# A change to a kernel

A Trainium2 kernel in Tile. Each change is traced through the code before it is run; then its result is given, and at the end why.

## The inputs

From the reference program:

~~~python
D_MODEL = 1024
BATCH = 1
SEQ = 128
DEPTH = 1
DEC_BATCH = 1
DEC_SEQ = 1024
PAST_LEN = 128
GRID_W = 64
HEAD_DIM = 64
ATTN_WIDTH = D_MODEL // 2
N_Q_HEADS = ATTN_WIDTH // HEAD_DIM
N_KV_HEADS = N_Q_HEADS // 4
KV_GROUP = N_Q_HEADS // N_KV_HEADS
AXIS_DIM = HEAD_DIM // 2
ROPE_THETA = 10000.0
ATTN_SCALE = HEAD_DIM ** -0.5
Q_BLOCK = 128
MLSTM_WIDTH = D_MODEL - ATTN_WIDTH
MLSTM_HEADS = 4
MLSTM_DK = MLSTM_WIDTH // MLSTM_HEADS
MLSTM_DV = MLSTM_DK
CHUNK = 128
D_FF = -(-8 * D_MODEL // (3 * 256)) * 256
EPS = 1e-6
F32 = jnp.float32
SPLIT_WIDTHS = [N_Q_HEADS * HEAD_DIM, N_KV_HEADS * HEAD_DIM, N_KV_HEADS * HEAD_DIM,
                MLSTM_WIDTH, MLSTM_WIDTH, MLSTM_WIDTH, MLSTM_WIDTH, 4 * MLSTM_HEADS]
N_IN = sum(SPLIT_WIDTHS)
SPLIT_POINTS = [int(v) for v in np.cumsum(SPLIT_WIDTHS)[:-1]]
kernel_name = 'hybrid_gqa_mlstm_diffusion_step'
_drawn_inputs = setup_inputs
def setup_inputs(seed: int = 0) -> dict:
    key = jax.random.key(seed)
    ks = jax.random.split(key, 24)
    nrm = lambda k, shape, s=1.0: jax.random.normal(k, shape, F32) * s
    base_gate = jnp.array([0.0, 1.0, 0.0, 1.0], F32)[:, None] * jnp.linspace(3.0, 6.0, MLSTM_HEADS, dtype=F32)[None, :]
    return {
        'x_prompt': nrm(ks[0], (BATCH, SEQ, D_MODEL)),
        'x_sample': nrm(ks[1], (DEC_BATCH, DEC_SEQ, D_MODEL)),
        'cache_k': nrm(ks[2], (DEC_BATCH, DEPTH, PAST_LEN, N_KV_HEADS, HEAD_DIM)),
        'cache_v': nrm(ks[3], (DEC_BATCH, DEPTH, PAST_LEN, N_KV_HEADS, HEAD_DIM)),
        'state_C': nrm(ks[4], (DEC_BATCH, DEPTH, 2, MLSTM_HEADS, MLSTM_DK, MLSTM_DV), 0.1),
        'state_n': nrm(ks[5], (DEC_BATCH, DEPTH, 2, MLSTM_HEADS, MLSTM_DK), 0.1),
        'state_m': nrm(ks[6], (DEC_BATCH, DEPTH, 2, MLSTM_HEADS), 0.5),
        'c': nrm(ks[7], (DEC_BATCH, D_MODEL)),
        'c_ctx': nrm(ks[8], (D_MODEL,)),
        'w_ada': nrm(ks[9], (DEPTH, D_MODEL, 6 * D_MODEL), 0.5 * D_MODEL ** -0.5),
        'b_ada': nrm(ks[10], (DEPTH, 6 * D_MODEL), 0.02),
        'norm1_w': 1.0 + nrm(ks[11], (DEPTH, D_MODEL), 0.05),
        'w_in': nrm(ks[12], (DEPTH, D_MODEL, N_IN), D_MODEL ** -0.5),
        'gate_bias': base_gate + nrm(ks[13], (DEPTH, 4, MLSTM_HEADS), 0.1),
        'q_norm_w': 1.0 + nrm(ks[14], (DEPTH, HEAD_DIM), 0.05),
        'k_norm_w': 1.0 + nrm(ks[15], (DEPTH, HEAD_DIM), 0.05),
        'mlstm_norm_w': 1.0 + nrm(ks[16], (DEPTH, MLSTM_WIDTH), 0.05),
        'w_out': nrm(ks[17], (DEPTH, D_MODEL, D_MODEL), D_MODEL ** -0.5),
        'norm2_w': 1.0 + nrm(ks[18], (DEPTH, D_MODEL), 0.05),
        'w_gu': nrm(ks[19], (DEPTH, D_MODEL, 2 * D_FF), D_MODEL ** -0.5),
        'w_down': nrm(ks[20], (DEPTH, D_FF, D_MODEL), D_FF ** -0.5),
        'final_norm_w': 1.0 + nrm(ks[21], (D_MODEL,), 0.05),
    }
def setup_inputs(seed=0):
    import zlib
    import numpy as np
    out = dict(_drawn_inputs(seed))
    spreads = {}
    factors = {'cache_k': 8.0,
     'cache_v': 8.0,
     'state_C': 8.0,
     'state_n': 8.0,
     'state_m': 8.0,
     'q_norm_w': 8.0,
     'mlstm_norm_w': 8.0,
     'norm2_w': 3.832}
    for name, (base, spread) in spreads.items():
        noise = np.random.default_rng([zlib.crc32(name.encode()), seed]).standard_normal(out[name].shape)
        drawn = base * np.exp(spread * noise) if base else spread * noise
        out[name] = __import__('jax').numpy.asarray(drawn.astype(out[name].dtype))
    for name, factor in factors.items():
        out[name] = (out[name] * factor).astype(out[name].dtype)
    return out
~~~

## The kernel

This version passes the check below. Parts that the changes do not touch are left out, as marked.

~~~python
import math
from contextlib import ExitStack
import concourse.bass as bass
import concourse.tile as tile
from concourse import mybir
from concourse._compat import with_exitstack
F32 = mybir.dt.float32
F32R = mybir.dt.float32r
F16 = mybir.dt.float16
BF16 = mybir.dt.bfloat16
I32 = mybir.dt.int32
AF = mybir.ActivationFunctionType
ALU = mybir.AluOpType
AX = mybir.AxisListType
PSUM = bass.MemoryType.PSUM
DRAM = bass.MemoryType.DRAM
P = 128
D = 1024
KD = D // P
NB = 9
NBL = 8
TOK = NB * P
NQ = 8
NKV = 2
HD = 64
NH = 4
N_IN = 2832
D_FF = 2816
NF = D_FF // P
EPS = 1e-6
CB = 3
NCH = NB // CB
CT = CB * P
GROUPS = [(0, 6), (6, 6), (12, 5), (17, 5)]
LAST = [(0, 6), (6, 6), (12, 6), (18, 4)]
PAIRS = [(0, 1), (2, 3), (4,), (5, 6), (7, 8)]
@with_exitstack
def hybrid_step(ctx: ExitStack, tc: tile.TileContext, I: dict, O: dict):
    nc = tc.nc
    mm = nc.tensor.matmul
# ... lines 41 to 43 left out
    dma = nc.sync.dma_start
    uid = [0]
    def nm(s):
        uid[0] += 1
        return f"{s}_{uid[0]}"
    def weave(main, side, n_main, n_side):
        due = 0.0
        for _ in main:
            due += n_side / n_main
            while due >= 1.0:
                next(side, None)
                due -= 1.0
    def emit(gen):
        for _ in gen:
            pass
    def chain(*gens):
        for g in gens:
            yield from g
    def xrow(b):
        if b == 0:
            return I["x_prompt"][0]
        return I["x_sample"][0, (b - 1) * P : b * P, :]
    def yrow(b):
        if b == 0:
            return O["y_prompt"][0]
        return O["y_sample"][0, (b - 1) * P : b * P, :]
    w_ada = I["w_ada"][0]
    w_in = I["w_in"][0]
    w_out = I["w_out"][0]
    w_gu = I["w_gu"][0]
    w_down = I["w_down"][0]
    cp = ctx.enter_context(tc.tile_pool(name="cp", bufs=1))
    wp = ctx.enter_context(tc.tile_pool(name="wp", bufs=1))
    drp = ctx.enter_context(tc.tile_pool(name="drp", bufs=1, space=DRAM))
    pB = ctx.enter_context(tc.tile_pool(name="pB", bufs=4, space=PSUM))
    def bank():
        return pB.tile([P, 512], F32, name=nm("mm"), tag="mm")
    q_d = [drp.tile([P, 512], F32, name=f"q_d{b}") for b in range(NB)]
    hm_d = drp.tile([TOK, 512], F32, name="hm_d")
    g_d = drp.tile([2, 2, D], F32, name="g_d")
    ident = cp.tile([P, P], F32, name="ident")
    dma(ident, I["k_ident"])
    def transpose(out, in_, n=P):
        nc.tensor.transpose(out, in_, ident[:n, :n])
    def bc(ap, axis, shape):
        return ap.unsqueeze(axis).to_broadcast(shape)
    def rsqrt(tp, ss, n, inv):
        v = tp.tile([P, 24], F32, name=nm("rv"), tag="rv", bufs=2)[:, :n]
        y = tp.tile([P, 24], F32, name=nm("ry"), tag="ry", bufs=2)[:, :n]
        t = tp.tile([P, 24], F32, name=nm("rt"), tag="rt", bufs=2)[:, :n]
        h = tp.tile([P, 24], I32, name=nm("rh"), tag="rh", bufs=2)[:, :n]
        dve.tensor_scalar(out=v, in0=ss, scalar1=inv, scalar2=EPS, op0=ALU.mult, op1=ALU.add)
        dve.tensor_scalar(out=h, in0=v.bitcast(I32), scalar1=1, scalar2=None, op0=ALU.logical_shift_right)
        dve.tensor_scalar(out=y.bitcast(I32), in0=h, scalar1=-1, scalar2=0x5F3759DF, op0=ALU.mult, op1=ALU.add)
        for _ in range(3):
            dve.tensor_tensor(out=t, in0=y, in1=y, op=ALU.mult)
            dve.scalar_tensor_tensor(out=t, in0=t, scalar=-0.5, in1=v, op0=ALU.mult, op1=ALU.mult)
            dve.scalar_tensor_tensor(out=y, in0=t, scalar=1.5, in1=y, op0=ALU.add, op1=ALU.mult)
        return y
    def sub(out, full, hi, eng):
        (dve if eng == "dve" else pool).tensor_tensor(out=out, in0=full, in1=hi, op=ALU.subtract)
    lo_count = [0]
    def load_piece(srcs, shape, dve_every=3):
        a, b = shape
        n = a * b
        def view(t):
            return t[:, :n].rearrange("p (a b) -> p a b", b=b)
        raw = wp.tile([P, 1024], F32, name=nm("raw"), tag="raw", bufs=2)
        hi = wp.tile([P, 1024], F32R, name=nm("whi"), tag="whi", bufs=5)
        lo = wp.tile([P, 1024], F32R, name=nm("wlo"), tag="wlo", bufs=5)
        for part, ap_ in srcs:
            dma(part(view(raw)), ap_)
        nc.scalar.copy(hi[:, :n], raw[:, :n])
        lo_count[0] += 1
        sub(lo[:, :n], raw[:, :n], hi[:, :n].bitcast(F32), "dve" if lo_count[0] % dve_every == 0 else "pool")
        return view(hi), view(lo)
    full_view = lambda v: v
    scale1 = cp.tile([P, KD, 2], F32, name="scale1")
    shift1 = cp.tile([P, KD, 2], F32, name="shift1")
    scale2 = cp.tile([P, KD, 2], F32, name="scale2")
    shift2 = cp.tile([P, KD, 2], F32, name="shift2")
    sil = cp.tile([P, KD, 2], F32, name="sil")
    bcol = cp.tile([P, 48], F32, name="bcol")
    ncol = cp.tile([P, 16], F32, name="ncol")
    vsc = cp.tile([P, 4], F32, name="vsc")
    es_a = ExitStack()
    pA = es_a.enter_context(tc.tile_pool(name="pA", bufs=4, space=PSUM))
    def bankA():
        return pA.tile([P, 512], F32, name=nm("wi"), tag="wi")
    es1 = ExitStack()
    gp = es1.enter_context(tc.tile_pool(name="gp", bufs=1))
    QT = gp.tile([P, 4, P], F32, name="QT")
    NM3 = gp.tile([P, 2, P], BF16, name="NM3")
    decb = gp.tile([P, P], F32, name="decb")
    maskb = gp.tile([P, 2, P], BF16, name="maskb")
    identb = gp.tile([P, P], BF16, name="identb")
    selb = gp.tile([P, 36], BF16, name="selb")
    es0 = ExitStack()
    p0 = es0.enter_context(tc.tile_pool(name="p0", bufs=1))
    es_w = ExitStack()
    awp = es_w.enter_context(tc.tile_pool(name="awp", bufs=1, side="right"))
    crow = p0.tile([16, P], F32, name="crow")
    nc.scalar.dma_start(crow[0:8, :], I["c_ctx"].rearrange("(k p) -> k p", p=P))
    nc.scalar.dma_start(crow[8:16, :], I["c"][0].rearrange("(k p) -> k p", p=P))
    brow = p0.tile([48, P], F32, name="brow")
    nc.scalar.dma_start(brow, I["b_ada"][0].rearrange("(k p) -> k p", p=P))
    nrow = p0.tile([16, P], F32, name="nrow")
# ... lines 151 to 153 left out
    for n in range(2):
        for k in range(KD):
            aw = awp.tile([P, D], F32, name=f"aw0_{n}_{k}")
# ... lines 157 to 159 left out
    for b in range(NB):
        x_t = p0.tile([P, D], F32, name=f"x{b}")
        dma(x_t, xrow(b))
        xs.append(x_t)
    ps = bank()
    transpose(ps[:, 0:16], crow, 16)
    cT = p0.tile([P, 16], F32, name="cT")
    dve.tensor_copy(cT, ps[:, 0:16])
    ps = bank()
# ... lines 169 to 172 left out
    thc = p0.tile([P, 16], F32, name="thc")
# ... lines 174 to 178 left out
    def cols_from_rows(out, n, j, r2):
        ps = bank()
        for k in range(4):
            transpose(ps[:, 2 * k : 2 * k + 2], r2[:, k * P : (k + 1) * P], 2)
        dve.tensor_tensor(out=out[:, 4 * j : 4 * j + 4, :], in0=ps[:, 0:8].rearrange("p (k c) -> p k c", c=2),
                          in1=bc(bcol[:, n * KD + 4 * j : n * KD + 4 * j + 4], 2, [P, 4, 2]), op=ALU.add)
    def finish_scale(out, w0):
        dve.tensor_scalar(out=out, in0=out, scalar1=1.0, scalar2=None, op0=ALU.add)
        dve.tensor_tensor(out=out, in0=out, in1=bc(ncol[:, w0 : w0 + KD], 2, [P, KD, 2]), op=ALU.mult)
    for n, out in ((0, shift1), (1, scale1)):
        banks = [bankA(), bankA()]
        for k in range(KD):
            for j in range(2):
                mm(banks[j][0:2, :], sil[:, k, :], ada_w[n][k][:, j * 512 : (j + 1) * 512], start=(k == 0), stop=(k == KD - 1))
        for j in range(2):
            r2 = p0.tile([2, 512], F32, name=nm("r20"), tag="r20", bufs=2)
            dve.tensor_copy(r2, banks[j][0:2, :])
            cols_from_rows(out, n, j, r2)
    finish_scale(scale1, 0)
    es_w.close()
    es_h = ExitStack()
    hp = es_h.enter_context(tc.tile_pool(name="hp", bufs=1, side="right"))
    hTh = [hp.tile([P, KD, CT], F32R, name=f"hTh{c}") for c in range(NCH)]
    hTl = [hp.tile([P, KD, CT], F32R, name=f"hTl{c}") for c in range(NCH)]
    kvp = es_h.enter_context(tc.tile_pool(name="kvp", bufs=1, side="right"))
    kall = kvp.tile([P, 10, NKV, HD], F32, name="kall")
    vall = kvp.tile([P, 10, NKV, HD], F32, name="vall")
    G = kvp.tile([P, 2, P], F32, name="G")
    gbias = kvp.tile([P, 16], F32, name="gbias")
    for c in range(NCH):
        ssx = p0.tile([P, CB], F32, name=f"ssx{c}")
        for i in range(CB):
            jk = p0.tile([P, D], BF16, name=nm("jk"), tag="jk", bufs=2)
            act(jk, xs[c * CB + i], AF.Square, accum_out=ssx[:, i : i + 1])
        rs = rsqrt(p0, ssx, CB, 1.0 / D)
        for i in range(CB):
            b = c * CB + i
            cnd = 0 if b == 0 else 1
            act(xs[b], xs[b], AF.Copy, scale=rs[:, i : i + 1])
            for half in range(2):
# ... lines 219 to 222 left out
                full = p0.tile([P, 4, P], F32, name=nm("full"), tag="full", bufs=3)
# ... lines 224 to 236 left out
    ones2 = cp.tile([P, 2, 2], F32R, name="ones2")
    onesf = cp.tile([P, 2, 2], F32, name="onesf")
# ... lines 239 to 242 left out
    def ada_rest(adp):
        def a2(dt=F32):
            return adp.tile([P, 512], dt, name=nm("a2"), tag="a2", bufs=5)
        for n in (2, 3, 4, 5):
            for j in range(2):
                accs = [adp.tile([P, 512], F32, name=nm("acc"), tag=f"acc{c}", bufs=1) for c in range(2)]
# ... lines 249 to 272 left out
                if n in (3, 4):
                    dve.tensor_copy(r2, ps[0:2, :])
                    cols_from_rows(shift2 if n == 3 else scale2, n, j, r2)
                else:
                    b2 = a2()[0:2, :]
                    dma(b2, I["b_ada"][0:1, lo : lo + 512].to_broadcast([2, 512]))
                    dve.tensor_tensor(out=r2, in0=ps[0:2, :], in1=b2, op=ALU.add)
                    if n == 5:
                        dve.tensor_scalar(out=r2, in0=r2, scalar1=0.5, scalar2=None, op0=ALU.mult)
                    dma(g_d[0 if n == 2 else 1, :, j * 512 : (j + 1) * 512], r2)
            if n == 4:
                finish_scale(scale2, KD)
            yield
    def linear_tok(pieces, c0, n, evac):
        for grp in PAIRS:
            banks = [bankA() for _ in grp]
            for k in range(KD):
                wh, wl = pieces[k // 2]
                for ps, b in zip(banks, grp):
                    c, i = divmod(b, CB)
                    sl = slice(i * P, (i + 1) * P)
                    ah, al = hTh[c][:, k, sl], hTl[c][:, k, sl]
                    mm(ps[:, :n], ah, wh[:, k % 2, c0 : c0 + n], start=(k == 0), stop=False)
                    mm(ps[:, :n], ah, wl[:, k % 2, c0 : c0 + n], start=False, stop=False)
                    mm(ps[:, :n], al, wh[:, k % 2, c0 : c0 + n], start=False, stop=(k == KD - 1))
                yield
            for ps, b in zip(banks, grp):
                evac(b, ps)
    dma(kall[:, 8], I["cache_k"][0, 0])
# ... lines 302 to 307 left out
        rows = w_in[2 * j * P : (2 * j + 2) * P, :].rearrange("(a p) n -> p a n", p=P)
# ... lines 309 to 312 left out
    def evac_kvg(b, ps):
        bi = 9 if b == 0 else b - 1
        nc.scalar.copy(kall[:, bi], ps[:, 0:128].rearrange("p (h d) -> p h d", d=HD))
        nc.scalar.copy(vall[:, bi], ps[:, 128:256].rearrange("p (h d) -> p h d", d=HD))
        dve.tensor_tensor(
            out=Gv[:, :, :, 4 * b : 4 * b + 4],
            in0=ps[:, 256:272].rearrange("p (d t h) -> p d t h", d=2, t=2),
            in1=gbias.rearrange("p (d t h) -> p d t h", d=2, t=2), op=ALU.add)
    emit(linear_tok(kvg, 0, 272, evac_kvg))
    def gate_work(mlp):
        def g1(name, dt=F32, rows=P):
            return mlp.tile([P, P + 1], dt, name=name, tag="cs", bufs=18)[0:rows, 0:P]
# ... lines 325 to 337 left out
        ps = bank()
# ... lines 339 to 366 left out
        for _ in range(10):
            yield
        ps = bank()
# ... lines 370 to 380 left out
        def blk(t, d, lo, hi):
            return t[:, d * 64 + 4 * lo : d * 64 + 4 * hi]
        def blkh(t, d, h):
            v = t[:, d * 64 : d * 64 + 36].rearrange("p (b h) -> p b h", h=4)[:, 1:9, h]
            return v if d == 0 else v[:, ::-1]
# ... lines 386 to 402 left out
        for _ in range(8):
            yield
        ps = bank()
# ... lines 406 to 414 left out
        NM = g1("NM")
# ... lines 416 to 429 left out
        for _ in range(6):
            yield
        ps = bank()
# ... lines 433 to 435 left out
        yield
    def square_pieces(src):
        return [load_piece([(full_view, src[2 * j * P : (2 * j + 2) * P, :].rearrange("(a p) n -> p a n", p=P))], (2, 512))
                for j in range(4)]
    def norm_rope(qp, cc, ss, x, nb, nh, w, rb):
        skip = nb - (rb[1] - rb[0])
        n = nb * nh
        sq = qp.tile([P, 1024], F32, name=nm("nr0"), tag="nr0", bufs=1)[:, 0 : n * HD].rearrange("p (h d) -> p h d", d=HD)
        xf = x.rearrange("p b h d -> p (b h) d")
        act(sq, xf, AF.Square)
        ssum = qp.tile([P, 20], F32, name=nm("nrs"), tag="nrs", bufs=2)[:, :n]
# ... lines 447 to 452 left out
        t2 = qp.tile([P, 1024], F32, name=nm("nr1"), tag="nr0", bufs=1)[:, 0 : n * HD].rearrange("p (b h d) -> p b h d", b=nb, d=HD)
# ... lines 454 to 466 left out
    def k_work(qp, cc, ss, kw):
# ... lines 468 to 474 left out
        qone = qp.tile([1, P], F32, name="qone")
        dve.memset(qone, 1.0)
        vm = qp.tile([P, 4], F32, name="vm")
        dve.tensor_reduce(out=vm[:, 0:1], in_=vall, axis=AX.XYZ, op=ALU.max, apply_absolute_value=True)
        for _ in range(3):
            yield
        ps = bank()
        transpose(ps[0:1, 0:P], vm[:, 0:1])
        v1 = qp.tile([1, 4], F32, name="v1")
        dve.tensor_reduce(out=v1[:, 0:1], in_=ps[0:1, 0:P], axis=AX.X, op=ALU.max)
        dve.tensor_scalar(out=v1[:, 0:1], in0=v1[:, 0:1], scalar1=2.0 ** -80, scalar2=None, op0=ALU.max)
        dve.tensor_scalar(out=v1[:, 1:2].bitcast(I32), in0=v1[:, 0:1].bitcast(I32), scalar1=0x7F800000, scalar2=None, op0=ALU.bitwise_and)
        dve.tensor_scalar(out=v1[:, 2:3].bitcast(I32), in0=v1[:, 1:2].bitcast(I32), scalar1=-1, scalar2=268 * 2 ** 23, op0=ALU.mult, op1=ALU.add)
        dve.tensor_scalar(out=v1[:, 3:4], in0=v1[:, 1:2], scalar1=2.0 ** -28, scalar2=None, op0=ALU.mult)
        for _ in range(4):
            yield
        ps = bank()
        mm(ps[:, 0:2], qone, v1[:, 2:4], start=True, stop=True)
        dve.tensor_copy(vsc[:, 0:2], ps[:, 0:2])
        yield
    def evac_q(qp, cc, ss, qw):
        held = {}
        def evac(b, ps):
            grp = next(g for g in PAIRS if b in g)
            if b == grp[0]:
                held["t"] = qp.tile([P, 2, NQ, HD], F32, name=nm("qraw"), tag="qraw", bufs=2)
            qr = held["t"]
            nc.scalar.copy(qr[:, b - grp[0]], ps.rearrange("p (h d) -> p h d", d=HD))
            if b == grp[-1]:
                nb = len(grp)
                norm_rope(qp, cc, ss, qr[:, 0:nb], nb, NQ, qw, (max(grp[0], 1) - 1, grp[-1]))
                for i, bb in enumerate(grp):
                    dma(q_d[bb], qr[:, i].rearrange("p h d -> p (h d)"))
        return evac
    mlp = es1.enter_context(tc.tile_pool(name="mlp", bufs=1))
    mwh = mlp.tile([P, 512], F32, name="mwh")
    dma(mwh, I["mlstm_norm_w"][0:1, :].to_broadcast([P, 512]))
    dve.tensor_scalar(out=mwh, in0=mwh, scalar1=0.5, scalar2=None, op0=ALU.mult)
    def qcol(i, d, b, h):
        c = d * 64 + b * 4 + h
        return QT[:, i, c : c + 1]
    MB = 9
    def head_pieces(h):
        pieces = []
        for j in range(4):
            rows = w_in[2 * j * P : (2 * j + 2) * P, 768:2816].rearrange("(a p) (t g n) -> p a t g n", p=P, t=4, g=NH)
            pieces.append(load_piece(
                [((lambda v, a=a: v[:, a, :].rearrange("p (t n) -> p t n", t=4)), rows[:, a, :, h, :]) for a in range(2)],
                (2, 512)))
        return pieces
    def head_project(h, st):
        pieces = head_pieces(h)
        st["q"] = [None] * NCH
        st["b"] = [None] * NB
        def evac(b, ps):
            kt = mlp.tile([P, P], F32, name=nm("kt"), tag="kt", bufs=MB)
            act(kt, ps[:, 0:P], AF.Copy, scale=P ** -0.5)
            va = mlp.tile([P, P + 1], F32, name=nm("va"), tag="va", bufs=MB)
            dve.tensor_copy(va[:, 0:P], ps[:, P : 2 * P])
            pool.memset(va[:, P : P + 1], 1.0)
            th = mlp.tile([P, P], F32, name=nm("th"), tag="th", bufs=2)
            act(th, ps[:, 2 * P : 3 * P], AF.Tanh, scale=0.5)
            so = mlp.tile([P, P], F32, name=nm("so"), tag="so", bufs=MB)
            dve.scalar_tensor_tensor(out=so, in0=th, scalar=1.0, in1=mwh[:, h * P : (h + 1) * P], op0=ALU.add, op1=ALU.mult)
            pt = bank()
            transpose(pt[:, 0:P], kt)
            kT = mlp.tile([P, P], F32, name=nm("kT"), tag="kT", bufs=MB)
            nc.scalar.copy(kT, pt[:, 0:P])
            st["b"][b] = (kT, kt, va, so)
        def q_group(cs):
# ... lines 545 to 552 left out
            for ps, c in zip(banks, cs):
                qT = mlp.tile([P, CT], F32, name=nm("qT"), tag="qTm", bufs=2 * NCH)
# ... lines 555 to 559 left out
    def head_mlstm(h, st):
        blocks = st["b"]
        states = {}
        for d in range(2):
            order = list(range(1, NB)) if d == 0 else list(range(NBL, 0, -1))
            c0 = mlp.tile([P, P + 1], F32, name=nm("cs"), tag="cs", bufs=18)
# ... lines 566 to 568 left out
            def weighted(b):
                wv = mlp.tile([P, P + 1], F32, name=nm("wv"), tag="wv", bufs=2)
                pool.tensor_scalar(out=wv, in0=blocks[b][2], scalar1=qcol(1, d, b, h), scalar2=None, op0=ALU.mult)
                return wv
# ... lines 573 to 575 left out
            for j, b in enumerate(seq):
# ... lines 577 to 581 left out
                cn = mlp.tile([P, P + 1], F32, name=nm("cs"), tag="cs", bufs=18)
# ... lines 583 to 592 left out
        hm = mlp.tile([P, NB, P], F32, name=nm("hm"), tag="hm", bufs=1)
        ssh = mlp.tile([P, NB], F32, name=nm("ssh"), tag="ssh", bufs=1)
        def weights(b):
# ... lines 596 to 601 left out
            dt = mlp.tile([P, 2, P], F32, name=nm("dt"), tag="dt", bufs=2)
            for d in range(2):
                act(dt[:, d], pd[:, (d + 1) * P : (d + 2) * P], AF.Exp, bias=qcol(0, d, b, h))
            sd = mlp.tile([P, 2, P], F32, name=nm("sd"), tag="sd", bufs=2)
# ... lines 606 to 609 left out
        for b in range(NB):
            qTb, sd = ahead.pop(0)
            _, _, va, so = blocks[b]
            nu = mlp.tile([P, 2, P + 1], F32, name=nm("nu"), tag="nu", bufs=2)
# ... lines 614 to 616 left out
            if b > 0:
# ... lines 618 to 620 left out
                it = mlp.tile([P, 2, P + 1], F32, name=nm("it"), tag="it", bufs=1)
# ... lines 622 to 632 left out
            dn = mlp.tile([P, 2], F32, name=nm("dn"), tag="dn", bufs=3)
# ... lines 634 to 641 left out
            jk = mlp.tile([P, P], BF16, name=nm("jkh"), tag="jkh", bufs=1)
# ... lines 643 to 649 left out
    def beside(*sides):
        due = [0.0] * len(sides)
        while True:
            for i, (g, rate) in enumerate(sides):
                due[i] += rate
                while due[i] >= 1.0:
                    next(g, None)
                    due[i] -= 1.0
            yield
    es_r = ExitStack()
    ada = ada_rest(es_r.enter_context(tc.tile_pool(name="adp", bufs=1, side="right")))
# ... lines 661 to 664 left out
    scan = head_mlstm(0, sts[0])
    weave(head_project(1, sts[1]), beside((scan, 1.1), (ada, 0.4)), 56, 56)
    emit(scan)
    scan = head_mlstm(1, sts[1])
# ... lines 669 to 672 left out
    es_r = ExitStack()
    qp = es_r.enter_context(tc.tile_pool(name="qp", bufs=1, side="right"))
    cc = qp.tile([P, NBL, HD], F32, name="cc")
    ss = qp.tile([P, NBL, HD], F32, name="ss")
    dma(cc, I["k_cos"].rearrange("(b p) d -> p b d", p=P))
    dma(ss, I["k_sin"].rearrange("(b p) d -> p b d", p=P))
    qw = qp.tile([P, HD], F32, name="qw")
    kw = qp.tile([P, HD], F32, name="kw")
    dma(qw, I["q_norm_w"][0:1, :].to_broadcast([P, HD]))
    dma(kw, I["k_norm_w"][0:1, :].to_broadcast([P, HD]))
    kwork = k_work(qp, cc, ss, kw)
    scan = head_mlstm(2, sts[2])
    weave(head_project(3, sts[3]), beside((scan, 1.1), (kwork, 0.3)), 56, 56)
    emit(scan)
    emit(kwork)
    scan = head_mlstm(3, sts[3])
    qlin = linear_tok(square_pieces(w_in[:, 0:512]), 0, 512, evac_q(qp, cc, ss, qw))
    weave((next(qlin, None) for _ in range(24)), scan, 24, 60)
    emit(scan)
    es1.close()
    ap = ctx.enter_context(tc.tile_pool(name="ap", bufs=1))
    kst = ap.tile([P, 4, NB * P], F32R, name="kst")
    kctx = ap.tile([P, 4, P], F32R, name="kctx")
    vs = ap.tile([P, 10, NKV, 2, HD], F16, name="vs")
    def kv_prep():
        for grp in ((9,), (0, 1, 2, 3), (4, 5, 6, 7), (8,)):
            n = len(grp) * P
            ps = bank()
            for j, i in enumerate(grp):
                transpose(ps[:, j * P : (j + 1) * P], kall[:, i].rearrange("p h d -> p (h d)"))
            dst = kctx if grp[0] == 9 else kst[:, :, grp[0] * P : grp[0] * P + n]
            for kv in range(NKV):
                own = slice(64 * kv, 64 * kv + 64)
                far = slice(64 - 64 * kv, 128 - 64 * kv)
                src = ps[own, 0:n]
                hi = dst[own, 3 * kv, :]
                nc.scalar.copy(hi, src)
                nc.scalar.copy(dst[far, kv + 1, :], src)
                sub(dst[far, 3 * kv, :], src, hi.bitcast(F32), "dve")
                sub(dst[own, kv + 1, :], src, hi.bitcast(F32), "dve")
            yield
        for i0 in (0, 5):
            v = vall[:, i0 : i0 + 5]
            dve.tensor_scalar(out=v, in0=v, scalar1=vsc[:, 0:1], scalar2=None, op0=ALU.mult)
            dve.tensor_copy(vs[:, i0 : i0 + 5, :, 0], v)
            sub(vs[:, i0 : i0 + 5, :, 1], v, vs[:, i0 : i0 + 5, :, 0], "dve")
        yield
    kvw = kv_prep()
    weave(qlin, kvw, 16, 5)
    emit(kvw)
    es_r.close()
    es_h.close()
    es_a.close()
    ap2 = ctx.enter_context(tc.tile_pool(name="ap2", bufs=1, side="right"))
    pS = ctx.enter_context(tc.tile_pool(name="pS", bufs=4, space=PSUM))
    def attention(c, oT):
        late = []
        for i in range(CB):
            b = c * CB + i
            nk = 1 if b == 0 else NB
            qr = ap.tile([P, NQ, HD], F32, name=nm("qr"), tag="qr", bufs=1)
            dma(qr.rearrange("p h d -> p (h d)"), q_d[b])
            qT = ap.tile([P, NQ, P], F32R, name=nm("qT"), tag="qT", bufs=1)
            flat = qr.rearrange("p h d -> p (h d)")
            ps = bank()
            for j in range(4):
                transpose(ps[:, j * P : (j + 1) * P], flat[:, j * P : (j + 1) * P])
            psv = ps.rearrange("p (j x) -> p j x", j=4)
            qv = qT.rearrange("p (j g) x -> p j g x", g=2)
            for g in range(2):
                own = slice(64 * g, 64 * g + 64)
                far = slice(64 - 64 * g, 128 - 64 * g)
                nc.scalar.copy(qv[own, :, g, :], psv[own])
                sub(qv[far, :, g, :], psv[own], qv[own, :, g, :].bitcast(F32), "dve")
            yield
            for h in range(NQ):
                kv = h // 4
                if h % 2 == 0:
                    phT = ap2.tile([P, 2, NB, P], F16, name=nm("phT"), tag="phT", bufs=2)
                    plT = ap2.tile([P, 2, NB, P], F16, name=nm("plT"), tag="plT", bufs=2)
                pr = ap2.tile([P, 3, CT], F32, name=nm("pr"), tag="pr", bufs=2)
                ph = ap2.tile([P, 3, CT], F16, name=nm("ph"), tag="ph", bufs=2)
                pl = ap2.tile([P, 3, CT], F16, name=nm("pl"), tag="pl", bufs=2)
                st = ap.tile([P, 12], F32, name=nm("st"), tag="st", bufs=4)
                if b == 0:
                    prv, phv, plv = pr[:, 0:1, 0:P], ph[:, 0:1, 0:P], pl[:, 0:1, 0:P]
                    parts, w, keys = 1, P, kctx
                else:
                    prv, phv, plv = pr, ph, pl
                    parts, w, keys = 3, CT, kst
                Ss = []
                for n in range(parts):
                    S = pS.tile([P, 512], F32, name=nm("S"), tag="S")
# ... lines 766 to 789 left out
                if h % 2 == 1:
                    def values(phT=phT, plT=plT, kv=kv, nk=nk, b=b, i=i, j=h // 2):
# ... lines 792 to 797 left out
                        ol = ap2.tile([64, 256], F32, name=nm("ol"), tag="ol", bufs=1)
                        act(ol, po[64:128, 0:256], AF.Copy, scale=vsc[64:128, 1:2])
                        for g in range(2):
                            dve.scalar_tensor_tensor(out=oT[64 * g : 64 * g + 64, j, i * P : (i + 1) * P],
                                                     in0=po[0:64, g * P : (g + 1) * P], scalar=vsc[0:64, 1:2],
                                                     in1=ol[:, g * P : (g + 1) * P], op0=ALU.mult, op1=ALU.add)
                    late.append(values)
        late.pop()()
        yield
    def new_oT():
        return ap2.tile([P, 4, CT], F32, name=nm("oT"), tag="oT", bufs=1)
    oT = new_oT()
    emit(attention(0, oT))
    fp = ctx.enter_context(tc.tile_pool(name="fp", bufs=1, side="right"))
    def a_tiles():
        return (fp.tile([P, KD, CT], F32R, name=nm("aTh"), tag="aTh", bufs=1),
                fp.tile([P, KD, CT], F32R, name=nm("aTl"), tag="aTl", bufs=1))
    def gate_bc(idx, c, n):
        cs = slice(n * 512, (n + 1) * 512)
        gl = fp.tile([P, 512], F32, name=nm("gl"), tag="gl", bufs=1)
        dma(gl, g_d[idx, 1:2, cs].to_broadcast([P, 512]))
        if c > 0:
            return lambda b: gl
        gx = fp.tile([P, 512], F32, name=nm("gx"), tag="gx", bufs=1)
        dma(gx, g_d[idx, 0:1, cs].to_broadcast([P, 512]))
        return lambda b: gx if b == 0 else gl
    def t2():
        return fp.tile([P, 512], F32, name=nm("t2"), tag="t2", bufs=4)
    def add_gated(x1, ps, g, n):
        cs = slice(n * 512, (n + 1) * 512)
        t = t2()
        dve.tensor_tensor(out=t, in0=ps, in1=g, op=ALU.mult)
        dve.tensor_tensor(out=x1[:, cs], in0=x1[:, cs], in1=t, op=ALU.add)
    def mix_tiles(c, oT, a):
        th, tl = a_tiles()
        a["mix"] = (th, tl)
        nc.scalar.copy(th[:, 0:4, :], oT)
        sub(tl[:, 0:4, :], oT, th[:, 0:4, :].bitcast(F32), "dve")
        yield
        for i in range(CB):
            b = c * CB + i
            hm = t2()
            dma(hm, hm_d[b * P : (b + 1) * P, :])
            ps = bank()
            for j in range(4):
                transpose(ps[:, j * P : (j + 1) * P], hm[:, j * P : (j + 1) * P])
            psv = ps.rearrange("p (j x) -> p j x", j=4)
            oh = th[:, 4:8, i * P : (i + 1) * P]
            nc.scalar.copy(oh, psv)
            sub(tl[:, 4:8, i * P : (i + 1) * P], psv, oh.bitcast(F32), "dve")
            yield
    def three_blocks(lhs, pieces, nk, done):
        for grp in ((0,), (1, 2)):
            banks = [bank() for _ in grp]
            for k in range(nk):
                wh, wl = pieces[k // 2]
                for ps, i in zip(banks, grp):
                    ah, al = lhs(k, i)
                    mm(ps, ah, wh[:, k % 2, :], start=(k == 0), stop=False)
                    mm(ps, ah, wl[:, k % 2, :], start=False, stop=False)
                    mm(ps, al, wh[:, k % 2, :], start=False, stop=(k == nk - 1))
                if k % 2 == 1:
                    yield
            for ps, i in zip(banks, grp):
                done(i, ps)
    def out_proj(c, a):
        th, tl = a["mix"]
        x1 = a["x1"] = []
        for i in range(CB):
            xt = fp.tile([P, D], F32, name=nm("x1"), tag="x1", bufs=6)
            dma(xt, xrow(c * CB + i))
            x1.append(xt)
        for n in range(2):
            g = gate_bc(0, c, n)
            pieces = square_pieces(w_out[:, n * 512 : (n + 1) * 512])
            yield from three_blocks(
                lambda k, i: (th[:, k, i * P : (i + 1) * P], tl[:, k, i * P : (i + 1) * P]),
                pieces, KD, lambda i, ps: add_gated(x1[i], ps, g(c * CB + i), n))
    def stats(x1, i):
        s1 = fp.tile([P, 1], F32, name=nm("s1"), tag="s1", bufs=3)
        jk = fp.tile([P, D], BF16, name=nm("jk"), tag="t2", bufs=4)
        act(jk, x1[i], AF.Square, accum_out=s1)
        return rsqrt(fp, s1, 1, 1.0 / D)
    def norm2(c, a):
        x1 = a["x1"]
        th, tl = a_tiles()
        a["h2"] = (th, tl)
        rs = [stats(x1, i) for i in range(CB)]
        yield
        for i in range(CB):
            b = c * CB + i
            cnd = 0 if b == 0 else 1
            for half in range(2):
                y = t2()
                act(y, x1[i][:, half * 512 : (half + 1) * 512], AF.Copy, scale=rs[i])
                ps = bank()
                for j in range(4):
                    transpose(ps[:, j * P : (j + 1) * P], y[:, j * P : (j + 1) * P])
                full = t2().rearrange("p (j x) -> p j x", j=4)
                for j in range(4):
                    k = half * 4 + j
                    dve.tensor_scalar(
                        out=full[:, j, :], in0=ps[:, j * P : (j + 1) * P],
                        scalar1=scale2[:, k, cnd : cnd + 1], scalar2=shift2[:, k, cnd : cnd + 1],
                        op0=ALU.mult, op1=ALU.add)
                oh = th[:, half * 4 : half * 4 + 4, i * P : (i + 1) * P]
                nc.scalar.copy(oh, full)
                sub(tl[:, half * 4 : half * 4 + 4, i * P : (i + 1) * P], full, oh.bitcast(F32), "dve")
                yield
    def gate_up(a, f0, nf):
        th, tl = a["h2"]
        acts = a["act"] = []
        for f in range(f0, f0 + nf):
            pg, pu = bank(), bank()
            for off, ps in ((0, pg), (D_FF, pu)):
                src = w_gu[:, off + f * P : off + (f + 1) * P].rearrange("(k p) n -> p k n", p=P)
                wh, wl = load_piece([(full_view, src)], (KD, P))
                for k in range(KD):
                    mm(ps[:, 0:CT], wh[:, k, :], th[:, k, :], start=(k == 0), stop=False)
                    mm(ps[:, 0:CT], wh[:, k, :], tl[:, k, :], start=False, stop=False)
                    mm(ps[:, 0:CT], wl[:, k, :], th[:, k, :], start=False, stop=(k == KD - 1))
                yield
            tn = fp.tile([P, CT], F32, name=nm("tn"), tag="tn", bufs=2)
            act(tn, pg[:, 0:CT], AF.Tanh, scale=0.5)
            dve.scalar_tensor_tensor(out=tn, in0=tn, scalar=1.0, in1=pu[:, 0:CT], op0=ALU.add, op1=ALU.mult)
            dve.tensor_tensor(out=tn, in0=tn, in1=pg[:, 0:CT], op=ALU.mult)
            ah = fp.tile([P, CT], F32R, name=nm("ah"), tag="ah", bufs=6)
            al = fp.tile([P, CT], F32R, name=nm("al"), tag="al", bufs=6)
            nc.scalar.copy(ah, tn)
            sub(al, tn, ah.bitcast(F32), "pool")
            acts.append((ah, al))
    def down(c, a, f0, nf, n):
        g = gate_bc(1, c, n)
        acts = a["act"]
        pieces = []
        for j in range(0, nf, 2):
            m = min(2, nf - j)
            rows = w_down[(f0 + j) * P : (f0 + j + m) * P, n * 512 : (n + 1) * 512].rearrange("(a p) n -> p a n", p=P)
            pieces.append(load_piece([(full_view, rows)], (m, 512)))
        yield from three_blocks(
            lambda k, i: (acts[k][0][:, i * P : (i + 1) * P], acts[k][1][:, i * P : (i + 1) * P]),
            pieces, nf, lambda i, ps: add_gated(a["x1"][i], ps, g(c * CB + i), n))
    def finish(c, a):
        x1 = a["x1"]
        fw = []
        for n in range(2):
            fw.append(fp.tile([P, 512], F32, name=nm("fw"), tag=("gl", "gx")[n], bufs=1))
            dma(fw[n], I["final_norm_w"][n * 512 : (n + 1) * 512].rearrange("(o n) -> o n", o=1).to_broadcast([P, 512]))
        for i in range(CB):
            r = stats(x1, i)
            for n in range(2):
                v = x1[i][:, n * 512 : (n + 1) * 512]
                dve.scalar_tensor_tensor(out=v, in0=v, scalar=r, in1=fw[n], op0=ALU.mult, op1=ALU.mult)
            dma(yrow(c * CB + i), x1[i])
            yield
    def down_last(c, a, f0, nf):
        gs, ws = [], []
        for n in range(2):
# ... lines 956 to 960 left out
            gl = fp.tile([P, 512], F32, name=nm("gl"), tag=("gl", "gx")[n], bufs=1)
            dma(gl, g_d[1, 1:2, n * 512 : (n + 1) * 512].to_broadcast([P, 512]))
            gs.append(gl)
        for i in range(CB):
            sl = slice(i * P, (i + 1) * P)
            for n in range(2):
                ps = bank()
                for k in range(nf):
                    wh, wl = ws[n][k // 2]
                    ah, al = a["act"][k][0][:, sl], a["act"][k][1][:, sl]
                    mm(ps, ah, wh[:, k % 2, :], start=(k == 0), stop=False)
                    mm(ps, ah, wl[:, k % 2, :], start=False, stop=False)
                    mm(ps, al, wh[:, k % 2, :], start=False, stop=(k == nf - 1))
                cs = slice(n * 512, (n + 1) * 512)
                t = t2()
                dve.tensor_tensor(out=t, in0=ps, in1=gs[n], op=ALU.mult)
                dve.tensor_tensor(out=a["x1"][i][:, cs], in0=a["x1"][i][:, cs], in1=t, op=ALU.add)
            yield
    cur = {}
    emit(mix_tiles(0, oT, cur))
    oT = new_oT()
    att = attention(1, oT)
    weave(out_proj(0, cur), att, 12, 4)
    weave(norm2(0, cur), att, 7, 4)
    for c in range(NCH):
        main = chain(*[chain(gate_up(cur, f0, nf), down(c, cur, f0, nf, 0), down(c, cur, f0, nf, 1)) for f0, nf in GROUPS[:-1]],
                     gate_up(cur, *GROUPS[-1]))
        f0, nf = GROUPS[-1]
        if c + 1 < NCH:
            weave(main, att, 70, 42)
            emit(att)
            nxt = {}
            mix = mix_tiles(c + 1, oT, nxt)
            weave(down(c, cur, f0, nf, 0), mix, 6, 6)
            emit(mix)
            emit(out_proj(c + 1, nxt))
            n2 = norm2(c + 1, nxt)
            weave(down(c, cur, f0, nf, 1), n2, 6, 7)
            emit(n2)
            emit(finish(c, cur))
            if c + 2 < NCH:
                oT = new_oT()
                att = attention(c + 2, oT)
            cur = nxt
        else:
            for f0, nf in LAST[:-1]:
                emit(chain(gate_up(cur, f0, nf), down(c, cur, f0, nf, 0), down(c, cur, f0, nf, 1)))
            emit(gate_up(cur, *LAST[-1]))
            fin = finish(c, cur)
            for _ in down_last(c, cur, *LAST[-1]):
                next(fin, None)
TC_OPTS = dict(schedule_with_timeline_sim=True)
_INS = ["x_prompt", "x_sample", "cache_k", "cache_v", "state_C", "state_n", "state_m", "c", "c_ctx",
        "w_ada", "b_ada", "norm1_w", "w_in", "gate_bias", "q_norm_w", "k_norm_w", "mlstm_norm_w",
        "w_out", "norm2_w", "w_gu", "w_down", "final_norm_w"]
_OUTS = [("y_prompt", (1, 128, 1024)), ("y_sample", (1, 1024, 1024)), ("new_cache_k", (1, 1, 128, 2, 64)),
# ... lines 1017 to 1026 left out
    inv = np.power(f(10000.0), -np.arange(0, 32, 2, dtype=f) / f(32)).astype(f)
# ... lines 1028 to 1036 left out
def kernel(**inputs):
# ... lines 1038 to 1044 left out
    for name, a in host.items():
        a = _np.ascontiguousarray(a)
        arrays[f"in_{name}_dram"] = a
        ins[name] = nc.dram_tensor(f"in_{name}_dram", a.shape, mybir.dt.from_np(a.dtype), kind="ExternalInput").ap()
    for name, shape in _OUTS:
        outs[name] = nc.dram_tensor(f"out_{name}_dram", shape, F32, kind="ExternalOutput").ap()
# ... lines 1051 to 1055 left out
~~~

## The check

Each version is built for the chip and then run in the instruction-level simulator with its race detector on. The run must end, and the outputs must be finite and agree with the reference within bounds. A version can fail by a data race, a semaphore race, a deadlock, NaN or inf, wrong values, a read of memory that it has not written, or a refusal by the build. The simulator fills memory that was never written with NaN and refuses most reads of bytes that still belong to an earlier tile. Tile gives a tile its slot at its first write; tiles of one tag take their slots in the order in which the code first writes them, while other ready work may be reordered; a deadlock over slots is found when the kernel is built.

## Change 1, to the kernel above

~~~diff
--- before.py
+++ after.py
@@ -31,9 +31,11 @@
 CB = 3
 NCH = NB // CB
 CT = CB * P
-GROUPS = [(0, 6), (6, 6), (12, 5), (17, 5)]
-LAST = [(0, 6), (6, 6), (12, 6), (18, 4)]
+GROUPS = [(0, 4), (4, 4), (8, 4), (12, 5), (17, 5)]
+LAST = [(0, 5), (5, 5), (10, 4), (14, 4), (18, 4)]
 PAIRS = [(0, 1), (2, 3), (4,), (5, 6), (7, 8)]
+QFIRST = [(0, 1), (2, 3)]
+QREST = [(4,), (5,), (6,), (7,), (8,)]
 @with_exitstack
 def hybrid_step(ctx: ExitStack, tc: tile.TileContext, I: dict, O: dict):
     nc = tc.nc
@@ -58,7 +60,8 @@
             pass
     def chain(*gens):
         for g in gens:
-            yield from g
+            for _ in g:
+                yield
     def xrow(b):
         if b == 0:
             return I["x_prompt"][0]
@@ -87,11 +90,11 @@
         nc.tensor.transpose(out, in_, ident[:n, :n])
     def bc(ap, axis, shape):
         return ap.unsqueeze(axis).to_broadcast(shape)
-    def rsqrt(tp, ss, n, inv):
-        v = tp.tile([P, 24], F32, name=nm("rv"), tag="rv", bufs=2)[:, :n]
-        y = tp.tile([P, 24], F32, name=nm("ry"), tag="ry", bufs=2)[:, :n]
-        t = tp.tile([P, 24], F32, name=nm("rt"), tag="rt", bufs=2)[:, :n]
-        h = tp.tile([P, 24], I32, name=nm("rh"), tag="rh", bufs=2)[:, :n]
+    def rsqrt(tp, ss, n, inv, cap=24):
+        v = tp.tile([P, cap], F32, name=nm("rv"), tag="rv", bufs=2)[:, :n]
+        y = tp.tile([P, cap], F32, name=nm("ry"), tag="ry", bufs=2)[:, :n]
+        t = tp.tile([P, cap], F32, name=nm("rt"), tag="rt", bufs=2)[:, :n]
+        h = tp.tile([P, cap], I32, name=nm("rh"), tag="rh", bufs=2)[:, :n]
         dve.tensor_scalar(out=v, in0=ss, scalar1=inv, scalar2=EPS, op0=ALU.mult, op1=ALU.add)
         dve.tensor_scalar(out=h, in0=v.bitcast(I32), scalar1=1, scalar2=None, op0=ALU.logical_shift_right)
         dve.tensor_scalar(out=y.bitcast(I32), in0=h, scalar1=-1, scalar2=0x5F3759DF, op0=ALU.mult, op1=ALU.add)
@@ -196,10 +199,10 @@
             cols_from_rows(out, n, j, r2)
     finish_scale(scale1, 0)
     es_w.close()
+    hp = ctx.enter_context(tc.tile_pool(name="hp", bufs=1, side="right"))
+    hTh = [hp.tile([P, KD, CT], F32R, name=f"hTh{c}", tag=f"b{2 * c}") for c in range(NCH)]
+    hTl = [hp.tile([P, KD, CT], F32R, name=f"hTl{c}", tag=f"b{2 * c + 1}") for c in range(NCH)]
     es_h = ExitStack()
-    hp = es_h.enter_context(tc.tile_pool(name="hp", bufs=1, side="right"))
-    hTh = [hp.tile([P, KD, CT], F32R, name=f"hTh{c}") for c in range(NCH)]
-    hTl = [hp.tile([P, KD, CT], F32R, name=f"hTl{c}") for c in range(NCH)]
     kvp = es_h.enter_context(tc.tile_pool(name="kvp", bufs=1, side="right"))
     kall = kvp.tile([P, 10, NKV, HD], F32, name="kall")
     vall = kvp.tile([P, 10, NKV, HD], F32, name="vall")
@@ -283,9 +286,9 @@
             if n == 4:
                 finish_scale(scale2, KD)
             yield
-    def linear_tok(pieces, c0, n, evac):
-        for grp in PAIRS:
-            banks = [bankA() for _ in grp]
+    def linear_tok(pieces, c0, n, evac, groups=PAIRS, new=bankA):
+        for grp in groups:
+            banks = [new() for _ in grp]
             for k in range(KD):
                 wh, wl = pieces[k // 2]
                 for ps, b in zip(banks, grp):
@@ -495,7 +498,7 @@
     def evac_q(qp, cc, ss, qw):
         held = {}
         def evac(b, ps):
-            grp = next(g for g in PAIRS if b in g)
+            grp = next(g for g in QFIRST + QREST if b in g)
             if b == grp[0]:
                 held["t"] = qp.tile([P, 2, NQ, HD], F32, name=nm("qraw"), tag="qraw", bufs=2)
             qr = held["t"]
@@ -686,11 +689,15 @@
     emit(scan)
     emit(kwork)
     scan = head_mlstm(3, sts[3])
-    qlin = linear_tok(square_pieces(w_in[:, 0:512]), 0, 512, evac_q(qp, cc, ss, qw))
-    weave((next(qlin, None) for _ in range(24)), scan, 24, 60)
+    w_q = square_pieces(w_in[:, 0:512])
+    ev_q = evac_q(qp, cc, ss, qw)
+    weave(linear_tok(w_q, 0, 512, ev_q, QFIRST), scan, 16, 66)
     emit(scan)
     es1.close()
+    es_a.close()
     ap = ctx.enter_context(tc.tile_pool(name="ap", bufs=1))
+    ap2 = ctx.enter_context(tc.tile_pool(name="ap2", bufs=1))
+    pS = ctx.enter_context(tc.tile_pool(name="pS", bufs=4, space=PSUM))
     kst = ap.tile([P, 4, NB * P], F32R, name="kst")
     kctx = ap.tile([P, 4, P], F32R, name="kctx")
     vs = ap.tile([P, 10, NKV, 2, HD], F16, name="vs")
@@ -717,14 +724,6 @@
             dve.tensor_copy(vs[:, i0 : i0 + 5, :, 0], v)
             sub(vs[:, i0 : i0 + 5, :, 1], v, vs[:, i0 : i0 + 5, :, 0], "dve")
         yield
-    kvw = kv_prep()
-    weave(qlin, kvw, 16, 5)
-    emit(kvw)
-    es_r.close()
-    es_h.close()
-    es_a.close()
-    ap2 = ctx.enter_context(tc.tile_pool(name="ap2", bufs=1, side="right"))
-    pS = ctx.enter_context(tc.tile_pool(name="pS", bufs=4, space=PSUM))
     def attention(c, oT):
         late = []
         for i in range(CB):
@@ -748,8 +747,8 @@
             for h in range(NQ):
                 kv = h // 4
                 if h % 2 == 0:
-                    phT = ap2.tile([P, 2, NB, P], F16, name=nm("phT"), tag="phT", bufs=2)
-                    plT = ap2.tile([P, 2, NB, P], F16, name=nm("plT"), tag="plT", bufs=2)
+                    pT = hp.tile([P, 2, 2, NB, P], F16, name=nm("pT"), tag=f"b{h // 2 % 2}")
+                    phT, plT = pT[:, 0], pT[:, 1]
                 pr = ap2.tile([P, 3, CT], F32, name=nm("pr"), tag="pr", bufs=2)
                 ph = ap2.tile([P, 3, CT], F16, name=nm("ph"), tag="ph", bufs=2)
                 pl = ap2.tile([P, 3, CT], F16, name=nm("pl"), tag="pl", bufs=2)
@@ -807,11 +806,19 @@
     def new_oT():
         return ap2.tile([P, 4, CT], F32, name=nm("oT"), tag="oT", bufs=1)
     oT = new_oT()
-    emit(attention(0, oT))
+    att = attention(0, oT)
+    weave(linear_tok(w_q, 0, 512, ev_q, QREST, bank), chain(kv_prep(), att), 40, 24)
+    es_r.close()
+    es_h.close()
     fp = ctx.enter_context(tc.tile_pool(name="fp", bufs=1, side="right"))
     def a_tiles():
-        return (fp.tile([P, KD, CT], F32R, name=nm("aTh"), tag="aTh", bufs=1),
-                fp.tile([P, KD, CT], F32R, name=nm("aTl"), tag="aTl", bufs=1))
+        return (hp.tile([P, KD, CT], F32R, name=nm("aTh"), tag="b2"),
+                hp.tile([P, KD, CT], F32R, name=nm("aTl"), tag="b3"))
+    def new_x1(c):
+        x1 = hp.tile([P, CB, D], F32, name=nm("x1"), tag=f"b{4 + c % 2}")
+        for i in range(CB):
+            dma(x1[:, i, :], xrow(c * CB + i))
+        return [x1[:, i, :] for i in range(CB)]
     def gate_bc(idx, c, n):
         cs = slice(n * 512, (n + 1) * 512)
         gl = fp.tile([P, 512], F32, name=nm("gl"), tag="gl", bufs=1)
@@ -828,12 +835,11 @@
         t = t2()
         dve.tensor_tensor(out=t, in0=ps, in1=g, op=ALU.mult)
         dve.tensor_tensor(out=x1[:, cs], in0=x1[:, cs], in1=t, op=ALU.add)
-    def mix_tiles(c, oT, a):
-        th, tl = a_tiles()
-        a["mix"] = (th, tl)
-        nc.scalar.copy(th[:, 0:4, :], oT)
-        sub(tl[:, 0:4, :], oT, th[:, 0:4, :].bitcast(F32), "dve")
+    def mix_attn(oT, th, tl):
+        nc.scalar.copy(th, oT)
+        sub(tl, oT, th.bitcast(F32), "dve")
         yield
+    def mix_mlstm(c, th, tl):
         for i in range(CB):
             b = c * CB + i
             hm = t2()
@@ -842,9 +848,9 @@
             for j in range(4):
                 transpose(ps[:, j * P : (j + 1) * P], hm[:, j * P : (j + 1) * P])
             psv = ps.rearrange("p (j x) -> p j x", j=4)
-            oh = th[:, 4:8, i * P : (i + 1) * P]
+            oh = th[:, :, i * P : (i + 1) * P]
             nc.scalar.copy(oh, psv)
-            sub(tl[:, 4:8, i * P : (i + 1) * P], psv, oh.bitcast(F32), "dve")
+            sub(tl[:, :, i * P : (i + 1) * P], psv, oh.bitcast(F32), "dve")
             yield
     def three_blocks(lhs, pieces, nk, done):
         for grp in ((0,), (1, 2)):
@@ -860,24 +866,23 @@
                     yield
             for ps, i in zip(banks, grp):
                 done(i, ps)
-    def out_proj(c, a):
-        th, tl = a["mix"]
-        x1 = a["x1"] = []
-        for i in range(CB):
-            xt = fp.tile([P, D], F32, name=nm("x1"), tag="x1", bufs=6)
-            dma(xt, xrow(c * CB + i))
-            x1.append(xt)
+    def out_half(half, jobs):
         for n in range(2):
-            g = gate_bc(0, c, n)
-            pieces = square_pieces(w_out[:, n * 512 : (n + 1) * 512])
-            yield from three_blocks(
-                lambda k, i: (th[:, k, i * P : (i + 1) * P], tl[:, k, i * P : (i + 1) * P]),
-                pieces, KD, lambda i, ps: add_gated(x1[i], ps, g(c * CB + i), n))
+            gs = [gate_bc(0, c, n) for c, _, _, _ in jobs[:1]]
+            pieces = []
+            for j in range(2):
+                r0 = half * 512 + 2 * j * P
+                rows = w_out[r0 : r0 + 2 * P, n * 512 : (n + 1) * 512].rearrange("(a p) n -> p a n", p=P)
+                pieces.append(load_piece([(full_view, rows)], (2, 512)))
+            for c, x1, th, tl in jobs:
+                yield from three_blocks(
+                    lambda k, i: (th[:, k, i * P : (i + 1) * P], tl[:, k, i * P : (i + 1) * P]),
+                    pieces, 4, lambda i, ps: add_gated(x1[i], ps, gs[0](c * CB + i), n))
     def stats(x1, i):
         s1 = fp.tile([P, 1], F32, name=nm("s1"), tag="s1", bufs=3)
         jk = fp.tile([P, D], BF16, name=nm("jk"), tag="t2", bufs=4)
         act(jk, x1[i], AF.Square, accum_out=s1)
-        return rsqrt(fp, s1, 1, 1.0 / D)
+        return rsqrt(fp, s1, 1, 1.0 / D, 1)
     def norm2(c, a):
         x1 = a["x1"]
         th, tl = a_tiles()
@@ -921,8 +926,8 @@
             act(tn, pg[:, 0:CT], AF.Tanh, scale=0.5)
             dve.scalar_tensor_tensor(out=tn, in0=tn, scalar=1.0, in1=pu[:, 0:CT], op0=ALU.add, op1=ALU.mult)
             dve.tensor_tensor(out=tn, in0=tn, in1=pg[:, 0:CT], op=ALU.mult)
-            ah = fp.tile([P, CT], F32R, name=nm("ah"), tag="ah", bufs=6)
-            al = fp.tile([P, CT], F32R, name=nm("al"), tag="al", bufs=6)
+            ah = fp.tile([P, CT], F32R, name=nm("ah"), tag="ah", bufs=5)
+            al = fp.tile([P, CT], F32R, name=nm("al"), tag="al", bufs=5)
             nc.scalar.copy(ah, tn)
             sub(al, tn, ah.bitcast(F32), "pool")
             acts.append((ah, al))
@@ -976,32 +981,53 @@
                 dve.tensor_tensor(out=t, in0=ps, in1=gs[n], op=ALU.mult)
                 dve.tensor_tensor(out=a["x1"][i][:, cs], in0=a["x1"][i][:, cs], in1=t, op=ALU.add)
             yield
-    cur = {}
-    emit(mix_tiles(0, oT, cur))
+    def prefill(xa, xb):
+        th, tl = a_tiles()
+        yield from mix_mlstm(0, th[:, 0:4], tl[:, 0:4])
+        yield from mix_mlstm(1, th[:, 4:8], tl[:, 4:8])
+        yield from out_half(1, [(0, xa, th[:, 0:4], tl[:, 0:4]), (1, xb, th[:, 4:8], tl[:, 4:8])])
+    def attn_half(c, x1, oT):
+        th, tl = a_tiles()
+        yield from mix_attn(oT, th[:, 0:4], tl[:, 0:4])
+        yield from out_half(0, [(c, x1, th[:, 0:4], tl[:, 0:4])])
+    cur, nxt = {}, {}
+    cur["x1"], nxt["x1"] = new_x1(0), new_x1(1)
+    weave(prefill(cur["x1"], nxt["x1"]), att, 22, 24)
+    emit(att)
+    oT0, oT = oT, None
+    first = attn_half(0, cur["x1"], oT0)
+    next(first)
     oT = new_oT()
     att = attention(1, oT)
-    weave(out_proj(0, cur), att, 12, 4)
+    weave(first, att, 8, 4)
     weave(norm2(0, cur), att, 7, 4)
     for c in range(NCH):
-        main = chain(*[chain(gate_up(cur, f0, nf), down(c, cur, f0, nf, 0), down(c, cur, f0, nf, 1)) for f0, nf in GROUPS[:-1]],
-                     gate_up(cur, *GROUPS[-1]))
-        f0, nf = GROUPS[-1]
         if c + 1 < NCH:
-            weave(main, att, 70, 42)
+            weave(chain(*[chain(gate_up(cur, f0, nf), down(c, cur, f0, nf, 0), down(c, cur, f0, nf, 1)) for f0, nf in GROUPS[:-1]],
+                        gate_up(cur, *GROUPS[-1])), att, 76, 44)
             emit(att)
-            nxt = {}
-            mix = mix_tiles(c + 1, oT, nxt)
-            weave(down(c, cur, f0, nf, 0), mix, 6, 6)
-            emit(mix)
-            emit(out_proj(c + 1, nxt))
+            f0, nf = GROUPS[-1]
+            if c == 1:
+                th, tl = a_tiles()
+                mix = chain(mix_attn(oT, th[:, 0:4], tl[:, 0:4]), mix_mlstm(2, th[:, 4:8], tl[:, 4:8]))
+                weave(down(c, cur, f0, nf, 0), mix, 4, 4)
+                emit(mix)
+                emit(out_half(0, [(2, nxt["x1"], th[:, 0:4], tl[:, 0:4])]))
+                emit(out_half(1, [(2, nxt["x1"], th[:, 4:8], tl[:, 4:8])]))
+            else:
+                half = attn_half(c + 1, nxt["x1"], oT)
+                weave(down(c, cur, f0, nf, 0), half, 4, 1)
+                emit(half)
             n2 = norm2(c + 1, nxt)
-            weave(down(c, cur, f0, nf, 1), n2, 6, 7)
+            weave(down(c, cur, f0, nf, 1), n2, 4, 7)
             emit(n2)
             emit(finish(c, cur))
             if c + 2 < NCH:
                 oT = new_oT()
                 att = attention(c + 2, oT)
-            cur = nxt
+                cur, nxt = nxt, {"x1": new_x1(c + 2)}
+            else:
+                cur = nxt
         else:
             for f0, nf in LAST[:-1]:
                 emit(chain(gate_up(cur, f0, nf), down(c, cur, f0, nf, 0), down(c, cur, f0, nf, 1)))
~~~

### Trace

**Step 1, hunks in order.**
- Constants: `GROUPS` and `LAST` get smaller groups; `QFIRST`, `QREST` are new.
- `chain`: `yield from` becomes a for loop.
- `rsqrt`: width `cap`, default 24.
- `hp`: moves to `ctx`; the six h tiles get tags b0..b5.
- `linear_tok`: parameters `groups`, `new`. `evac_q` searches `QFIRST + QREST`.
- Q projection: first half on `bankA`. `es_a` closes early; `ap2` (now left) and `pS` open early. The old kv_prep block and closes go.
- `attention`: one `pT` under b0/b1 replaces phT, plT.
- The second half of Q runs on `bank`, beside kv_prep and attention(0).
- `a_tiles` goes to b2/b3, `new_x1` to b4/b5.
- `mix_tiles` and `out_proj` split into `mix_attn`, `mix_mlstm`, `out_half`, `prefill`, `attn_half`.
- `stats` uses cap 1; `ah`/`al` get 5 buffers; main loop rewritten.

**Step 2, group tables.** GROUPS sums 4+4+4+5+5 = 22 with starts 0,4,8,12,17. LAST sums 5+5+4+4+4 = 22 with starts 0,5,10,14,18. The largest group is 5, equal to `bufs=5` on `ah`. Each gate_up is followed by both downs of its group before the next gate_up, so old tiles have all readers emitted. A 5-wide down loads m = 2,2,1, three pieces; the last 4-wide group needs 2 per n, 4 in all, under whi's 5.

**Step 3, does the chain change matter?** `weave(..., chain(kv_prep(), att), 40, 24)` abandons the chain half used, and `att` goes on later. With `yield from`, closing the abandoned chain would close att. The for loop only holds an iterator reference, and the name `att` keeps the generator alive. `weave(prefill(...), att, 22, 24)` therefore resumes it.

**Step 4, Q halves.** QFIRST gives 2 × 8 = 16 yields, matching 16; the main generator is exhausted, so evac of blocks 0..3 is emitted before `es_a.close()`. QREST gives 5 × 8 = 40. Attention(0) reads `q_d[0]`, `q_d[1]`, `q_d[2]`, all written in QFIRST. norm_rope for (4,) receives nb 1 and rb (3,4), skip 0; for (0,1) rb (0,1), skip 1. The four `w_q` pieces stay live through QREST, and neither kv_prep nor the visible attention calls load_piece. The side's first five steps are kv_prep, so kst, kctx and vs are written before attention's first read.

**Step 5, tags of hp, walked.** h chunks: chunk 0 in b0,b1; chunk 1 in b2,b3; chunk 2 in b4,b5. Does pT overwrite an h tile still wanted? QREST reads blocks 4..8, chunks 1 and 2 only; chunk 0's last readers (blocks 0..2) are emitted in QFIRST. Tile then waits for their release.
pT: h=0 b0, h=2 b1, h=4 b0, h=6 b1, next block b0. This is the alternation that two buffers gave, so the readers of a pair stand equally far from the reuse. The lines that pop most `late` entries are left out, but the distance is unaltered.
Bytes: h tile 8·384·4 = 12288; pT 2·2·9·128·2 = 9216; x1 3·1024·4 = 12288. All fit the slot.

**Step 6, b2/b3.** Order of tiles: hTh1/hTl1, prefill, attn_half(0), norm2(0), attn_half(1), norm2(1), the c==1 mix, norm2(2). Prefill has 3+3+16 = 22 yields and is exhausted before `next(first)`. norm2(0) follows the whole of `first` (8 yields). At c=0, attn_half(1) replaces norm2(0)'s tiles only after `gate_up(cur, *GROUPS[-1])`, their last reader, is emitted. At c=1 the same holds for the mix. No tile is written before an earlier tile's readers appear in the code.

**Step 7, b4/b5.** new_x1(0) in b4 and new_x1(1) in b5 follow exhaustion of QREST, the last reader of chunk 2. new_x1(2) goes to b4 after `emit(finish(c, cur))` at c=0. Chunk 1 stays in b5 through c=1.

**Step 8, oT, one buffer.** `next(first)` emits mix_attn reading oT0; then new_oT. At c=0 attn_half(1) reads oT before the next new_oT. At c=1 no newer one is created. Order holds.

**Step 9, gl and gx, one buffer each.** In `weave(down(...,0), half, 4, 1)` the side steps once, at main's fourth yield, and that step ends at mix_attn. `gate_bc` of out_half is called only in `emit(half)`, after down's add_gated. At c=1 mix uses t2, not gl. No cycle. `gs[0]` from job c=0 picks gx only for b==0, so job c=1 receives gl rightly.

**Step 10, arithmetic.** Half 1 uses w_out rows 512..1023 with the mLSTM tiles, half 0 rows 0..511 with attention; k runs 0..3 and pieces[k//2] 0..1. x1 receives both products times the gate, which is linear. The lambdas' c, x1, n are consumed inside their iteration.

**Step 11, stats.** norm2 keeps three rsqrt results on `ry` with 2 buffers. Result 2 needs result 0 released, by ACT copies emitted later that do not depend on result 2. Ready work can move ahead, so the wait ends; cap changes width only, and n=1 fits.

**Step 12, pools and PSUM.** Right side: hp, kvp, qp; es_r closes before es_h, then fp opens. Left: es1 closes before ap, ap2. pB 4 + pS 4 = 8 banks. QREST holds one pB bank; prefill's pair takes two.

**Step 13, space.** Limit about 212,800 bytes. These sum to 181664.
QREST phase adds kvp 11328 and visible qp 18432: 211424, leaving about 1,400.
fp phase: gl,gx 4096; t2 8192; s1 96; tn 3072; ah,al 15360; rsqrt 256: 31072. Total 212736, leaving about 100. At cap 24 it would be 213248 and overflow. Left-out lines of norm_rope, k_work and attention could add tiles; none visible does.

**Step 14, operands.** x1 slices are ordinary [P,1024] SBUF views, pT halves ordinary views, and hm_d and g_d are fully written before es_r reopens. No GpSimd access to PSUM is added: subs from PSUM name "dve".

**Step 15, forecast.** No fault follows. The riskiest access is the write of pT into b0/b1 while QREST still reads h tiles, closed by `QREST = [(4,), (5,), (6,), (7,), (8,)]`. The remaining risk is the space margin of about 100 bytes, then a slot cycle. A pass is expected.

Verdict before the run: it passes the check (chance of passing: 82 in 100).

### Result

The version passed the check.

## Why change 1 passed

A near version read memory that it had not written, or went out of bounds:

~~~text
RuntimeError: Attempt to read data for sbuf tensor oT_1207_5174 (id: 1003) accessed memory that's potentially conflicting with
  - x6_157 (line 163, id: 46)
  - x7_159 (line 163, id: 47)
  - so_916_4083 (line 539, id: 792)
  - va_920_4091 (line 534, id: 795)
~~~

From that version to this one:

~~~diff
--- before.py
+++ after.py
@@ -61,5 +61,6 @@
     def chain(*gens):
         for g in gens:
-            yield from g
+            for _ in g:
+                yield
     def xrow(b):
         if b == 0:
~~~

The easiest place to break is `weave(linear_tok(w_q, 0, 512, ev_q, QREST, bank), chain(kv_prep(), att), 40, 24)`. The side gets at most 24 steps. The first five are `kv_prep`'s yields, so the chain is dropped while it stands inside `att`.

The deciding rule is Python's, seen in the code: closing a generator suspended in `yield from g` also closes `g`. A generator suspended in `for _ in g: yield` only drops its reference. The name `att` still holds attention(0), so `weave(prefill(...), att, 22, 24)` and `emit(att)` carry it to its end, and `oT` is filled before `mix_attn` reads it.

The near version differs only in that loop. There the dropped chain closed `att`; each later `next(att, None)` returned at once and `emit(att)` emitted nothing. The rest of the writes to `oT` never entered the program. The simulator then refused a read of `oT_1207_5174` whose bytes still belonged to `x6`, `x7`, `so` and `va`. The message does not name the reader; it is likely `nc.scalar.copy(th, oT)` in `mix_attn`.

The kernel before the change ran `emit(attention(0, oT))` whole and put no generator needed later into `chain`.

On a chip. No chip run of this version is shown, and a pass in the simulator leaves that open.

The trace in hindsight. The forecast was right. Step 3 decided it: it saw that the chain is abandoned and that the `for` loop leaves `att` alive. Step 15 then ranked the `pT` write as riskiest instead.

Step 14 is false: "hm_d and g_d are fully written before es_r reopens". `head_mlstm(2, ...)` and `head_mlstm(3, ...)` are emitted after the second `es_r`; their `emit(scan)` precedes `es1.close()`. Step 6 is false in "the whole of `first` (8 yields)": `attn_half` yields 9 times, 8 after `next(first)`.

The byte sums of step 13 recount correctly, with `qp` and any further tiles resting on left-out lines. The pass settles the doubts over space and a slot cycle.

To carry over. When a generator that will be resumed later is wrapped in another that may be dropped unfinished, check whether the wrapper delegates with `yield from`. Dropping it then closes the inner generator, and its remaining instructions are silently never emitted.
